# A change to a kernel

A Trainium2 kernel in raw Bass. Each change is traced through the code before it is run; then its result is given, and at the end why.

## The inputs

From the reference program:

~~~python
D_MODEL = 1024
BATCH = 1
SEQ = 256
DEPTH = 2
N_A = DEPTH // 2
N_B = DEPTH - N_A
FOX_HEADS = 16
FOX_HEAD_DIM = D_MODEL // FOX_HEADS
DIFF_HEADS = 8
DIFF_HEAD_DIM = D_MODEL // (2 * DIFF_HEADS)
DIFF_V_DIM = 2 * DIFF_HEAD_DIM
N_EXPERTS = 16
N_GROUPS = 4
EXPERTS_PER_GROUP = N_EXPERTS // N_GROUPS
TOP_K = 2
D_EXPERT = 512
Q_BLOCK = 128
DEEPNORM_ALPHA = (2 * DEPTH) ** 0.25
DEEPNORM_BETA = (8 * DEPTH) ** -0.25
LN_EPS = 1e-5
NEG_INF = -1e30
kernel_name = "yoco_fox_diffattn_grouped_moe_deepnorm_adaln"
_drawn_inputs = setup_inputs
def setup_inputs(seed: int = 0) -> dict:
    key = jax.random.key(seed)
    keys = jax.random.split(key, 32)
    f32 = jnp.float32
    D = D_MODEL
    kd = DIFF_HEADS * DIFF_HEAD_DIM
    def normal(i, shape, scale):
        return scale * jax.random.normal(keys[i], shape, f32)
    x = normal(0, (BATCH, SEQ, D), 1.0)
    c = normal(1, (BATCH, D), 1.0)
    ada_w = normal(2, (DEPTH, D, 6 * D), 0.5 * D ** -0.5)
    ada_b = normal(3, (DEPTH, 6 * D), 0.02)
    ln_attn_g = 1.0 + normal(4, (DEPTH, D), 0.02)
    ln_attn_b = normal(5, (DEPTH, D), 0.02)
    ln_ffn_g = 1.0 + normal(6, (DEPTH, D), 0.02)
    ln_ffn_b = normal(7, (DEPTH, D), 0.02)
    fox_w_in = jnp.concatenate([
        normal(8, (N_A, D, 2 * D), D ** -0.5),
        normal(9, (N_A, D, D), DEEPNORM_BETA * D ** -0.5),
        normal(10, (N_A, D, FOX_HEADS), D ** -0.5),
    ], axis=-1)
    fox_b_f = 3.0 + normal(11, (N_A, FOX_HEADS), 1.0)
    fox_w_o = normal(12, (N_A, D, D), DEEPNORM_BETA * D ** -0.5)
    kv_ada_w = normal(13, (D, 2 * D), 0.5 * D ** -0.5)
    kv_ada_b = normal(14, (2 * D,), 0.02)
    kv_w = jnp.concatenate([
        normal(15, (D, 2 * kd), D ** -0.5),
        normal(16, (D, DIFF_HEADS * DIFF_V_DIM), DEEPNORM_BETA * D ** -0.5),
    ], axis=-1)
    diff_w_q = normal(17, (N_B, D, 2 * kd), D ** -0.5)
    diff_lambda = normal(18, (N_B, 4, DIFF_HEAD_DIM), 0.1)
    diff_norm_g = 1.0 + normal(19, (N_B, DIFF_V_DIM), 0.02)
    diff_w_o = normal(20, (N_B, DIFF_HEADS * DIFF_V_DIM, D), DEEPNORM_BETA * D ** -0.5)
    router_w = normal(21, (D, N_EXPERTS), D ** -0.5)
    router_b = normal(22, (N_EXPERTS,), 0.01)
    moe_w_gate = normal(23, (DEPTH, N_EXPERTS, D, D_EXPERT), D ** -0.5)
    moe_w_up = normal(24, (DEPTH, N_EXPERTS, D, D_EXPERT), D ** -0.5)
    moe_w_down = normal(25, (DEPTH, N_EXPERTS, D_EXPERT, D), DEEPNORM_BETA * D_EXPERT ** -0.5)
    return {"x": x, "c": c, "ada_w": ada_w, "ada_b": ada_b,
            "ln_attn_g": ln_attn_g, "ln_attn_b": ln_attn_b, "ln_ffn_g": ln_ffn_g, "ln_ffn_b": ln_ffn_b,
            "fox_w_in": fox_w_in, "fox_b_f": fox_b_f, "fox_w_o": fox_w_o,
            "kv_ada_w": kv_ada_w, "kv_ada_b": kv_ada_b, "kv_w": kv_w,
            "diff_w_q": diff_w_q, "diff_lambda": diff_lambda, "diff_norm_g": diff_norm_g, "diff_w_o": diff_w_o,
            "router_w": router_w, "router_b": router_b,
            "moe_w_gate": moe_w_gate, "moe_w_up": moe_w_up, "moe_w_down": moe_w_down}
def setup_inputs(seed=0):
    import zlib
    import numpy as np
    out = dict(_drawn_inputs(seed))
    spreads = {}
    factors = {'kv_ada_b': 3.612, 'diff_norm_g': 8.0}
    for name, (base, spread) in spreads.items():
        noise = np.random.default_rng([zlib.crc32(name.encode()), seed]).standard_normal(out[name].shape)
        drawn = base * np.exp(spread * noise) if base else spread * noise
        out[name] = __import__('jax').numpy.asarray(drawn.astype(out[name].dtype))
    for name, factor in factors.items():
        out[name] = (out[name] * factor).astype(out[name].dtype)
    return out
~~~

## The kernel

This version passes the check below. Parts that the changes do not touch are left out, as marked.

~~~python
import math
from contextlib import ExitStack
import concourse.bass as bass
from concourse import mybir
ALU = mybir.AluOpType
ACT = mybir.ActivationFunctionType
AX = mybir.AxisListType
F32 = mybir.dt.float32
I32 = mybir.dt.int32
P = 128
RING = 6
CAP = 64
BIG = 1e30
FAR = 1e33
def build(nc, x, x_t, cols_in, ada_w, ada_b, ln_attn_g, ln_attn_b, ln_ffn_g, ln_ffn_b, fox_w_in, fox_w_f, fox_w_o,
# ... lines 16 to 18 left out
    _, S, D = x.shape
    NE = router_b.shape[0]
# ... lines 21 to 23 left out
    KC = D // P
    NB = S // P
# ... lines 26 to 31 left out
    ROUNDS = (S - CAP) // OCAP
# ... lines 33 to 37 left out
    N_K, N_V, N_Q, N_WO, N_MOE = [[], []], [[], []], [[], []], [[], []], []
    pieces = []
    def ada(gi, *quarters):
        which, group = ((0, 0), (0, 1), (0, 2), (1, 0), (2, 0), (2, 1), (2, 2))[gi]
# ... lines 42 to 63 left out
    cols(N_WO[0], fox_w_o, 0, 0, 1)
# ... lines 65 to 72 left out
    cols(N_Q[1], diff_w_q, 0, 0)
    ada(6, 2, 3)
    cols(N_Q[1], diff_w_q, 0, 1)
# ... lines 76 to 94 stand in the diff
    SH = [(0, 0), (1, 1), (3, 0), (4, 0), (5, 1)]
    M_NORM = (None, 0, 1, 1, 2)
    GATE = [(1, 0), (2, 1), (5, 0), (6, 1)]
# ... lines 98 to 104 stand in the diff
            return ctx.enter_context(nc.sbuf_tensor(name, shape, dt))
        def sem(name):
            return ctx.enter_context(nc.semaphore(name))
        ring = sb("ring", [P, RING, 4096])
        stream = sb("stream", [P, 2 * NB, D])
        xres, h = stream[:, 0:NB, :], stream[:, NB:2 * NB, :]
        hT = sb("hT", [P, KC, S])
# ... lines 112 to 114 left out
        gbc = sb("gbc", [P, 2, D])
        spare = sb("spare", [P, 8, 512])
        lnw = spare[:, 0:4, :].rearrange("p (a c) n -> p a (c n)", a=2)
# ... lines 118 to 124 left out
        ident = sb("ident", [P, P])
        ones = sb("ones", [P, P])
        before = sb("before", [P, P])
# ... lines 128 to 140 left out
        fold = sb("fold", [P, 2, 512])
# ... lines 142 to 156 left out
        ps = ctx.enter_context(nc.psum_tensor("ps", [P, 8, 512], F32))
        taken = [0]
        def part(rowcount, *shape):
            n = math.prod(shape)
            a = arena[0:rowcount, taken[0]:taken[0] + n]
            taken[0] += n
            assert taken[0] <= ARENA
            names = "abc"[:len(shape)]
            if len(shape) == 1:
                return a
            return a.rearrange(f"p ({' '.join(names)}) -> p {' '.join(names)}",
                               **{names[i]: shape[i] for i in range(1, len(shape))})
# ... lines 169 to 183 left out
        oT = [acc[:, :, :].rearrange("p a (c s) -> p (a c) s", s=S), hT]
        o_rows = acc[:, :, :].rearrange("p (b a) n -> p b (a n)", b=NB)
        fT = fold[:, 0, 0:S]
        fz = fold[0:FROWS, :, :].rearrange("p a (b s) -> p (a b) s", s=S)
        taken[0] = 0
        xsT = part(P, KC, NSLOT + CAP)
        gu = part(P, 2, FE)
        sg = part(P, 2, 4, CAP)
        aT = part(P, 2, 4 * CAP)
        y = part(P, D)
        put = part(P, NB, 2 * CAP)
        putT = part(P, S)
        opos = part(P, NB)
        oput = fold[:, 1, S:S + NB * P].rearrange("p (b s) -> p b s", b=NB)
# ... lines 198 to 203 stand in the diff
        lT = fold[:, 0, 0:S]
        hcols = h[:, :, :].rearrange("p b d -> p (b d)").rearrange("p (k s) -> p k s", k=KC)
# ... lines 206 to 208 left out
        hflat = hT[:, :, :].rearrange("p k s -> p (k s)")
# ... lines 210 to 217 stand in the diff
        small_in = sem("small_in")
# ... lines 219 to 228 left out
        xn_r = sem("xn_r")
# ... lines 230 to 234 left out
        mod_row = sem("mod_row")
        gate_mm = sem("gate_mm")
        y_mm = sem("y_mm")
        ht_mm = sem("ht_mm")
        ht_ready = [sem("ht_ready_act"), sem("ht_ready_dve")]
# ... lines 240 to 243 left out
        f_steps = sem("f_steps")
# ... lines 245 to 247 left out
        wo_r = sem("wo_r")
# ... lines 249 to 266 left out
        r_std = sem("r_std")
        x_ready = sem("x_ready")
# ... lines 269 to 293 left out
        o_pe = sem("o_pe")
        o_act = sem("o_act")
        o_dve = sem("o_dve")
# ... lines 297 to 299 left out
        def slot(n):
            return SLOT[n]
        def room(n):
            if SLOT[n] < RING:
                return ring[:, SLOT[n], :]
            if SLOT[n] == RING:
                return spare[:, :, :].rearrange("p a n -> p (a n)")
            return stream[:, :, :].rearrange("p b d -> p (b d)")
# ... lines 308 to 314 stand in the diff
            def __init__(self, eng, s):
                self.eng, self.sem, self.n = eng, s, 0
            def __call__(self, ins):
                ins.then_inc(self.sem, 1)
                self.n += 1
                self.eng.wait_ge(self.sem, self.n)
        def turned_bank(b, k):
            return ps[:, 4 + 2 * b + k // 4, (k % 4) * P:(k % 4 + 1) * P]
        def modulation(m, k):
            return modc[:, m, 0, k:k + 1], modc[:, m, 1, k:k + 1]
        def ada_cols(gi, v=None):
            lo = COLS_ADA + 2 * KC * gi
            return colb[:, lo:lo + 2 * KC] if v is None else colb[:, lo + KC * v:lo + KC * (v + 1)]
        def ln_cols(norm, which):
            lo = COLS_LN + KC * (2 * norm + which)
# ... lines 330 to 342 stand in the diff
            w = wcols(n)
            for k in ks:
                if k == 0:
                    ins = alu.tensor_scalar(dst, w[:, 0, :], csig[:, 0:1], None, ALU.mult)
                else:
                    ins = alu.scalar_tensor_tensor(out=dst, in0=w[:, k, :], scalar=csig[:, k:k + 1], in1=dst,
                                                   op0=ALU.mult, op1=ALU.add)
                if k < KC - 1:
                    chain(ins)
                else:
                    ins.then_inc(used[slot(n)], 1)
        SMALL = 4
        UNITS0 = 8 + 1 + 4
# ... lines 356 to 373 left out
        def unit_filled(eng, u):
            kind, val = pj_done[u]
            if kind == "pj_mm":
                eng.wait_ge(pj_mm, val)
            else:
                spent(eng, val)
        def q_filled(eng, l, c):
            if c % 4 == 3:
                spent(eng, N_Q[l][c // 4])
            else:
                eng.wait_ge(q_mm, 6 * l + 3 * (c // 4) + c % 4 + 1)
# ... lines 385 to 388 left out
        def proj_units(l):
            first = (GATE_UNIT + 1, UNITS0 + 8)[l]
            us = [(UNITS0 * l + u, "k", kT[:, u, :]) for u in range(8)]
# ... lines 392 to 394 left out
            return us
# ... lines 396 to 402 stand in the diff
            def expert_loads(l):
                for i in range(PAIRS):
                    for j in range(6):
# ... lines 406 to 411 stand in the diff
                            sp.wait_ge(x_ready, NB * (2 * l + 1))
                        if 6 * i + j == RING + 1:
                            sp.wait_ge(res_mm, l + 1)
                        sp.dma_start(room(n), w[l, e]).then_inc(full[SLOT[n]], 16)
            def gate_bias(norm):
                lo = 2 * D + 3 * D * (norm % 2)
                sp.dma_start(gbc[:, norm % 2, :], ada_b[norm // 2, lo:lo + D].partition_broadcast(P)
                             ).then_inc(gb_in[norm % 2], 16)
            def norm_rows(norm):
                if norm % 2:
                    sp.wait_ge(used[RING], SLOT[:N_MOE[norm // 2] + 3 * NE].count(RING))
                for i, w in enumerate(((ln_attn_g, ln_attn_b), (ln_ffn_g, ln_ffn_b))[norm % 2]):
                    sp.dma_start(lnw[:, i, :], w[norm // 2, :].partition_broadcast(P)).then_inc(lw_in, 16)
            sp.dma_start(colb[:, :], cols_in[:, :]).then_inc(c_in, 16)
            for n in range(N_MOE[0]):
                if n == 2:
                    sp.dma_start(hcols, x_t[:, :, :]).then_inc(x_in, 16)
                if n == N_V[0][1]:
                    for b in range(NB):
# ... lines 431 to 438 stand in the diff
            expert_loads(0)
            sp.wait_ge(xn_r, 4)
            gate_bias(2)
            for n in range(N_MOE[0] + 3 * NE, N_MOE[1]):
                if n == N_ADA[5][0]:
                    sp.wait_ge(x_ready, NB)
                    norm_rows(1)
# ... lines 446 to 453 stand in the diff
            norm_rows(3)
            for b in range(NB):
                sp.wait_ge(x_ready, 3 * NB + b + 1)
                sp.dma_start(out[0, b * P:(b + 1) * P, :], h[:, b, :]).then_inc(stored, 16)
            sp.wait_ge(stored, 16 * NB)
        @block.gpsimd
        def _(pool):
            link = Chain(pool, pch)
            g = nc.gpsimd
            link(g.memset(ident[:, :], 0.0))
            g.affine_select(out=ident[:, :], in_=ident[:, :], compare_op=ALU.not_equal, fill=1.0, base=0,
# ... lines 465 to 495 left out
            def gained(norm):
                pool.wait_ge(lw_in, 32 * (norm + 1))
                pool.wait_ge(xn_r, 4 * (norm + 1))
                for b in (1, 0):
                    link(g.tensor_tensor(xres[:, b, :], h[:, b, :], lnw[:, 0, :], ALU.mult))
                    g.tensor_tensor(xres[:, b, :], xres[:, b, :], lnw[:, 1, :], ALU.add).then_inc(x_ready, 1)
# ... lines 502 to 504 left out
            def windows(l):
                def overflow(i, j):
# ... lines 507 to 509 left out
                    with pool.If(n > 0):
                        pool.wait_ge(over_tab, l + 1)
                        o0 = pool.value_load(tabw[0:1, 0, bass.ds(e, 1)], min_val=0, max_val=S)
                        with pool.Fori(b, b + n) as r:
# ... lines 514 to 516 left out
                            at = nc.s_assert_within((r - b) * NE + e, 0, ROUNDS * NE - 1)
# ... lines 518 to 520 left out
                            pool.wait_ge(o_pe, r * 5 + 1)
# ... lines 522 to 560 left out
        def _(act):
# ... lines 562 to 569 left out
            def modulated(out, in_, m, k):
                g_, b_ = modulation(m, k)
                return a.activation(out, in_, ACT.Identity, scale=g_, bias=b_)
            def first_turned(half):
                act.wait_ge(x_in, 16)
                act.wait_ge(cols_r, half + 1)
                for k in range(4 * half, 4 * half + 4, 2):
                    modulated(hT[:, k, :], hcols[:, k, :], 0, k).then_inc(ht_ready[0], 1)
            for half in range(2):
                spent(act, N_ADA[0][2 * half])
                a.activation(parts[:, 2 * half, :], ps[:, 2 * half, :], ACT.Copy).then_inc(part_ev[0], 1)
                first_turned(half)
            def mod_row_out(gi):
                for n in N_ADA[gi]:
                    spent(act, n)
                a.activation(mrow[:, MROW[gi], :], ps[:, mod_bank(gi), :], ACT.Copy).then_inc(mod_row, 1)
            def turned(m):
# ... lines 587 to 596 stand in the diff
                act.wait_ge(x_ready, NB * (M_NORM[m] + 1))
                for b in range(NB):
                    for k in range(4):
                        modulated(hcols[:, k, b * P:(b + 1) * P], turned_bank(b, k), m, k).then_inc(ht_ready[0], 1)
# ... lines 601 to 638 left out
            def heads_turned(q, bank):
                act.wait_ge(ot_mm, q + 1)
                a.activation(hT[:, 2 * q:2 * q + 2, :].rearrange("p a b -> p (a b)"), ps[:, bank, :],
# ... lines 642 to 645 left out
            def experts(l):
                def overflow(i, j):
                    n = act.value_load(tabn[0:1, bass.ds(i * 2 + j, 1)], min_val=0, max_val=ROUNDS)
                    b = act.value_load(tabb[0:1, bass.ds(i * 2 + j, 1)], min_val=0, max_val=2 * NE * ROUNDS)
                    with act.If(n > 0):
# ... lines 651 to 657 stand in the diff
                    act.wait_ge(ga_mm, KC * l + k + 1)
                    modulated(xsT[:, k, 0:NSLOT], ps[:, gather_bank(k), :], (1, 4)[l], k).then_inc(xs_ev[0], 1)
                act.wait_ge(tab, l + 1)
                for i in range(PAIRS):
# ... lines 662 to 664 left out
                    spent(act, n0 + 1)
# ... lines 666 to 689 left out
            turned(1)
            router_exp(0)
# ... lines 692 to 697 stand in the diff
            turned_again(3)
            for (u, kind, dst) in us[8:]:
# ... lines 700 to 726 left out
        def _(dve):
# ... lines 728 to 738 left out
            d.tensor_copy(crep[:, :, :], csig[:, :].unsqueeze(2).broadcast_to([P, KC, 32])).then_inc(csil, 1)
# ... lines 740 to 742 left out
            d.tensor_reduce(strips[:, :], ident[:, 0:P:32], AX.X, ALU.add).then_inc(strips_r, 1)
# ... lines 744 to 752 left out
            d.tensor_scalar(identa[:, :], ident[:, :], ALPHA, None, ALU.mult).then_inc(strips_r, 1)
            def modulated(out, in_, m, k):
                g_, b_ = modulation(m, k)
                return d.tensor_scalar(out, in_, g_, b_, ALU.mult, ALU.add)
# ... lines 757 to 760 left out
            def mod_rows(gi):
                dve.wait_ge(mod_mm, SUMS[gi])
                d.tensor_copy(mrow[:, MROW[gi], :], ps[:, mod_bank(gi), :]).then_inc(mod_row, 1)
            def mod_cols(gi, bank):
                dve.wait_ge(mt_mm, gi)
                turned_ = ps[:, bank, :].rearrange("p (k j r) -> p j k r", k=4, j=4)[:, :, :, 0]
                cols_ = ada_cols(gi).rearrange("p (j k) -> p j k", j=4)
                d.tensor_tensor(cols_, cols_, turned_, ALU.add).then_inc(mc_r, 1)
                dve.wait_ge(mc_r, gi)
            def gate_row(norm, bank):
                dve.wait_ge(gate_mm, norm + 1)
                dve.wait_ge(gb_in[norm % 2], 16 * (norm // 2 + 1))
                d.scalar_tensor_tensor(out=gbc[:, norm % 2, :],
                                       in0=ps[:, bank:bank + 2, :].rearrange("p a b -> p (a b)"), scalar=1.0,
                                       in1=gbc[:, norm % 2, :], op0=ALU.add, op1=ALU.add).then_inc(gr_r, 1)
                dve.wait_ge(gr_r, norm + 1)
            def fold_cols(m):
                g_, b_ = modc[:, m, 0, :], modc[:, m, 1, :]
                link(d.tensor_tensor(g_, ln_cols(M_NORM[m], 0), ada_cols(*SC[m]), ALU.mult))
                link(d.tensor_tensor(b_, ln_cols(M_NORM[m], 1), ada_cols(*SC[m]), ALU.mult))
                d.tensor_tensor(b_, b_, ada_cols(*SH[m]), ALU.add).then_inc(cols_r, 1)
                dve.wait_ge(cols_r, m + 2)
            def first_cols(half):
                lo = 4 * half
                for which, (gi, v_) in enumerate((SC[0], SH[0])):
                    at = 2 * half + which
                    dve.wait_ge(col_mm, at + 1)
                    ins = d.tensor_tensor(modc[:, 0, which, lo:lo + 4], ps[:, 4 + at, 0:4],
                                          ada_cols(gi, v_)[:, lo:lo + 4], ALU.add)
                    if which:
                        ins.then_inc(cols_r, 1)
                        dve.wait_ge(cols_r, half + 1)
                    else:
                        link(ins)
            def first_turned(half):
                dve.wait_ge(x_in, 16)
# ... lines 797 to 807 stand in the diff
                    for k in range(4, KC):
                        modulated(hcols[:, k, b * P:(b + 1) * P], turned_bank(b, k), m, k).then_inc(ht_ready[1], 1)
# ... lines 810 to 815 left out
            def forget_gate():
# ... lines 817 to 821 left out
                d.tensor_copy(ncum[0:FROWS, 0:P], ncum[0:FROWS, P:2 * P]).then_inc(f_steps, 1)
# ... lines 823 to 840 left out
            def pair_out(p):
                dve.wait_ge(pv_mm, p + 1)
                d.tensor_copy(oT[0][:, p, :], ps[:, 6, 0:S]).then_inc(o_ev, 1)
            def head_out(hd):
                dve.wait_ge(o_pow, hd + 1)
                d.tensor_tensor(o_rows[:, :, hd * P:(hd + 1) * P],
                                ps[:, 5 + hd % 2, 0:S].rearrange("p (b n) -> p b n", b=NB),
                                ss[:, hd, 2, :].unsqueeze(2).broadcast_to([P, NB, P]), ALU.mult).then_inc(o_ev, 1)
            def heads_turned(q, bank):
                dve.wait_ge(ot_mm, q + 1)
                d.tensor_scalar(hT[:, 2 * q:2 * q + 2, :].rearrange("p a b -> p (a b)"), ps[:, bank, :],
                                normg, None, ALU.mult).then_inc(ot_ev[1], 1)
# ... lines 853 to 859 stand in the diff
                dve.wait_ge(ex, 2 * (HF + 2 * hd + 2))
                t = 2 * (hd % 2)
                link(d.reciprocal(rr[:, t + 1, :], rs[:, t + 1, :]))
                link(d.scalar_tensor_tensor(out=rr[:, t, :], in0=rr[:, t + 1, :], scalar=lam2[:, 0:1], in1=rs[:, t, :],
                                            op0=ALU.mult, op1=ALU.mult))
                for q, (lo, hi) in enumerate(((0, P), (P, 3 * P))):
# ... lines 866 to 872 left out
            def norm_sums(norm, b, s_):
                half = slice(512 * s_, 512 * s_ + 512)
# ... lines 875 to 889 left out
            def last_normed(norm, b):
# ... lines 891 to 894 left out
                d.scalar_tensor_tensor(out=h[:, b, :], in0=h[:, b, :], scalar=st[:, 8 + b:9 + b], in1=lnw[:, 1, :],
                                       op0=ALU.mult, op1=ALU.add).then_inc(x_ready, 1)
# ... lines 897 to 904 left out
            def post_norm(norm):
                if norm:
                    dve.wait_ge(x_ready, NB * norm)
# ... lines 908 to 936 left out
            def route(l):
# ... lines 938 to 947 left out
                d.tensor_tensor(t3(0), lgt, mxr.unsqueeze(2).broadcast_to([P, NB, NE]), ALU.subtract).then_inc(rt_dve, 1)
# ... lines 949 to 1020 left out
            def experts(l):
# ... lines 1022 to 1034 left out
                def gated(out, lo, bank, done):
                    for q, part_ in enumerate((slice(0, CAP), slice(CAP, P))):
                        half = slice(512 * q, 512 * q + 512)
                        d.tensor_tensor(out[lo:lo + CAP, half], ps[part_, bank, :], gbc[part_, 1, half],
                                        ALU.mult).then_inc(done, 1)
                def overflow(i, j):
                    e = i * 2 + j
                    d.tensor_scalar(opos[:, :].unsqueeze(2), pos[:, :, bass.ds(e, 1)], float(OCAP - CAP), None,
                                    ALU.add).then_inc(o_pos, 1)
                    dve.wait_ge(o_pos, i * 2 + (NE * l + j + 1))
                    n = dve.value_load(tabn[0:1, bass.ds(e, 1)], min_val=0, max_val=ROUNDS)
# ... lines 1046 to 1059 stand in the diff
                            d.tensor_tensor(osg[:, :, :], osg[:, :, :], gt[:, :, 0:OCAP], ALU.mult).then_inc(o_dve, 1)
                            dve.wait_ge(o_dve, k + 5)
# ... lines 1062 to 1075 stand in the diff
                    overflow(i, 0)
                    put_pair(i)
# ... lines 1078 to 1083 left out
                    spent(dve, n0 + 4)
                    gated(y, 0, 4, y_ev[0])
                    spent(dve, n0 + 5)
# ... lines 1087 to 1094 left out
            for t in range(2):
                link(d.tensor_tensor(lamt[:, :], lamin[:, 2 * t, :], lamin[:, 2 * t + 1, :], ALU.mult))
                ins = d.tensor_reduce(lam2[:, t:t + 1], lamt[:, :], AX.X, ALU.add)
                if t == 0:
                    link(ins)
                else:
                    ins.then_inc(lam_r, 1)
# ... lines 1102 to 1140 left out
            mod_cols(2, 4)
            gate_row(1, 5)
            fold_cols(1)
            post_norm(0)
            turned(1)
            route(0)
            fold_cols(2)
# ... lines 1148 to 1158 stand in the diff
            share(5, 3)
            for (u, kind, dst) in us[8:10]:
# ... lines 1161 to 1166 left out
            mod_cols(5, 4)
# ... lines 1168 to 1207 left out
        def _(pe):
            t = nc.tensor
            def mod_product(gi, ks=range(KC)):
                ns = N_ADA[gi]
                for n in ns:
                    landed(pe, n)
                for k in ks:
                    for j, n in enumerate(ns):
                        mm = t.matmul(ps[32 * j:32 * j + 32, mod_bank(gi), :], crep[:, k, :], wcols(n)[:, k, :],
                                      start=(k == 0), stop=(k == KC - 1))
                        if k == KC - 1:
                            mm.then_inc(used[slot(n)], 1)
            def mod_sum(gi, quarters=range(4)):
                for j in quarters:
# ... lines 1222 to 1228 stand in the diff
                    mm = t.matmul(ps[32 * j:32 * j + 32, mod_bank(gi), :], ones[:, 0:32], acc[:, j, :],
                                  start=True, stop=True)
                mm.then_inc(mod_mm, 1)
            def idle_work(n, bank):
                for _ in range(n):
                    t.matmul(ps[:, bank, 0:3 * P], ones[:, :], maskf[:, :], start=True, stop=True)
            def first_modulation():
                pe.wait_ge(consts, 10)
                idle_work(3, 0)
                pe.wait_ge(strips_r, 3)
                pe.wait_ge(csil, 2)
                for at, n in enumerate(N_ADA[0]):
# ... lines 1241 to 1245 left out
                    mm.then_inc(used[slot(n)], 1)
                    pe.wait_ge(part_ev[at % 2], at // 2 + 1)
# ... lines 1248 to 1251 left out
                    if at < 3:
                        idle_work((4, 6, 3)[at], at + 1)
            def turn_mod(gi, bank):
                pe.wait_ge(mod_row, gi)
                for kk in range(4):
                    mm = t.transpose(ps[:, bank, kk * P:(kk + 1) * P], mrow[:, MROW[gi], kk * P:(kk + 1) * P], ident[:, :])
                mm.then_inc(mt_mm, 1)
            def spread_gate(norm, bank):
                gi, v_ = GATE[norm]
                pe.wait_ge(mod_row, gi)
                for q in range(2):
                    mm = t.matmul(ps[:, bank + q, :], sel(32 * (2 * v_ + q)), mrow[:, MROW[gi], :], start=True, stop=True)
# ... lines 1264 to 1287 stand in the diff
                if u >= 4 and u - UNITS0 not in (0, 1, 2, 3):
                    if u - 4 == GATE_UNIT:
                        pe.wait_ge(f_steps, 1)
                    else:
                        pe.wait_ge(pj_ev[u % 2], pj_even(u - 3) if u % 2 == 0 else pj_odd(u - 3))
            def turned_units(u, ns, src):
# ... lines 1294 to 1299 stand in the diff
                                          start=(k == 0), stop=(k == KC - 1))
                        mm.then_inc(used[slot(piece)] if cc == 3 else pj_mm, 1)
                        u += 1
                return u
            def natural_units(u, ns):
                for piece in ns:
                    landed(pe, piece)
                    for b in range(NB):
                        unit_free(u)
                        for k in range(KC):
                            mm = t.matmul(ps[:, u % 4, :], hT[:, k, b * P:(b + 1) * P], wcols(piece)[:, k, :],
                                          start=(k == 0), stop=(k == KC - 1))
                        mm.then_inc(used[slot(piece)] if b == 1 else pj_mm, 1)
                        u += 1
                return u
            def query_unit(l, c, src):
# ... lines 1316 to 1318 left out
                at = PAIRS_H * l + c
                if at:
                    pe.wait_ge(q_ev, at)
                pe.wait_ge(mod_row, (1, 5 if c < 5 else 6)[l])
# ... lines 1323 to 1325 left out
                mm.then_inc(used[slot(n)] if c % 4 == 3 else q_mm, 1)
            def scores(G, chunk, forgetting):
# ... lines 1328 to 1330 left out
                rows = [slice(0, 64), slice(64, P)]
# ... lines 1332 to 1355 left out
            def fox_values(p):
# ... lines 1357 to 1360 left out
                else:
                    pe.wait_ge(mod_row, 2)
# ... lines 1363 to 1381 left out
            def turn_heads(q, bank=7):
# ... lines 1383 to 1389 left out
                for k in (2 * q, 2 * q + 1):
                    for b in range(NB):
                        o = (k % 2) * S + b * P
                        mm = t.transpose(ps[:, bank, o:o + P], o_rows[:, b, k * P:(k + 1) * P], ident[:, :])
                mm.then_inc(ot_mm, 1)
# ... lines 1395 to 1401 stand in the diff
                        mm.then_inc(y_mm, 1)
                    if b == 1:
                        mm.then_inc(used[slot(n)], 1)
            def out_weights(l, count):
                pe.wait_ge(wo_r, 4 * l + count)
            def scored(G):
                pe.wait_ge(mx, 4 * (G + 1))
            def route(l):
                m = (1, 4)[l]
                if l == 0:
                    mod_product(3, range(2, 4))
# ... lines 1413 to 1433 left out
                at = 64
                t.matmul(ps[:, 1, at:at + NB * NE], before[:, :], both, start=True, stop=True)
                t.matmul(ps[:, 1, at + NB * NE:at + 2 * NB * NE], ones[:, :], both, start=True, stop=True).then_inc(rt_mm, 1)
# ... lines 1437 to 1440 left out
            def residual(l, b):
                pe.wait_ge(x_ready, 2 * NB * l + 2 - b)
# ... lines 1443 to 1449 left out
            def experts(l):
                def gather():
                    def part_(k, b):
# ... lines 1453 to 1460 left out
                    for k in range(KC):
# ... lines 1462 to 1464 left out
                        part_(k, 1).then_inc(ga_mm, 1)
# ... lines 1466 to 1497 left out
                def overflow(i, j):
                    n = pe.value_load(tabn[0:1, bass.ds(i * 2 + j, 1)], min_val=0, max_val=ROUNDS)
# ... lines 1500 to 1523 stand in the diff
                                                  start=False, stop=True, skip_group_check=True)
                            mm.then_inc(o_pe, 1)
# ... lines 1526 to 1528 left out
                for i in range(PAIRS):
# ... lines 1530 to 1542 left out
                    gate_up(i, 1, lambda k: xw[:, 1, k, 0:CAP], 5, (0,)).then_inc(used[slot(n0)], 1)
                    gate_up(i, 1, lambda k: xw[:, 1, k, 0:CAP], 5, (1,)).then_inc(used[slot(n0 + 1)], 1)
# ... lines 1545 to 1551 left out
                    add_back(0, 0, putT, y).then_inc(used[slot(n0 + 2)], 1)
                    add_back(0, 1, putT, y).then_inc(used[slot(n0 + 3)], 1)
# ... lines 1554 to 1561 left out
                    down(i, 0, lambda f: aT[:, 0, f * CAP:(f + 1) * CAP], 4).then_inc(used[slot(n0 + 4)], 1)
# ... lines 1563 to 1568 left out
                    down(i, 1, lambda f: aT[:, 1, f * CAP:(f + 1) * CAP], 5).then_inc(used[slot(n0 + 5)], 1)
# ... lines 1570 to 1594 left out
            pe.wait_ge(pj_ev[0], pj_even(UNITS0))
            pe.wait_ge(pj_ev[1], pj_odd(UNITS0))
            pe.wait_ge(f_steps, 1)
# ... lines 1598 to 1627 left out
            turn_mod(2, 4)
# ... lines 1629 to 1632 left out
            turn_stream(0)
            route(0)
# ... lines 1635 to 1641 stand in the diff
            u = natural_units(u, N_V[1][1:])
            stream_turned(3)
            turn_mod(5, 4)
# ... lines 1645 to 1647 left out
            pe.wait_ge(pj_ev[0], pj_even(2 * UNITS0 - 1))
            pe.wait_ge(pj_ev[1], pj_odd(2 * UNITS0 - 1))
# ... lines 1650 to 1701 left out
def _laid_out(np, a):
    def column_pieces(w):
        rows, cols = w.shape
        return w.reshape(rows // P, P, cols // 512, 512).transpose(2, 1, 0, 3).reshape(cols // 512, P, -1)
    def row_pieces(w):
        n, e, rows, cols = w.shape
# ... lines 1708 to 1739 left out
def kernel(**inputs):
# ... lines 1741 to 1747 left out
    for name in _INS:
        a = _np.ascontiguousarray(laid[name])
        arrays[f"in_{name}_dram"] = a
        args.append(nc.dram_tensor(f"in_{name}_dram", a.shape, _mybir.dt.from_np(a.dtype), kind="ExternalInput").ap())
    for i, (shape, dtype) in enumerate(_OUTS):
        dt = _mybir.dt.from_np(_np.dtype(dtype))
        args.append(nc.dram_tensor(f"out_{i}_dram", shape, dt, kind="ExternalOutput").ap())
# ... lines 1755 to 1757 left out
~~~

## The check

Each version is built for the chip and then run in the instruction-level simulator with its race detector on. The run must end, and the outputs must be finite and agree with the reference within bounds. A version can fail by a data race, a semaphore race, a deadlock, NaN or inf, wrong values, a read of memory that it has not written, or a refusal by the build. The simulator fills memory that was never written with NaN and refuses most reads of bytes that still belong to an earlier tile. The race detector takes semaphore waits and drains, with what follows from them, as order. Queue order serves between TensorE's matmuls and transposes, except in the row-tile case below; on another engine it does not order a compute instruction's write after an earlier compute instruction's read, whatever the distance. It also counts as data races, when nothing orders them, two engines on one PSUM bank and 32-partition quadrant, reads included; two matmuls from different row tiles of one tiling mode into one bank and quadrant; and two Pool instructions in which different Q7 cores both read or both write the same 16 partitions, the cores being counted from each operand's start partition. A wait on an engine's compute instruction covers its earlier compute instructions. Most reads of SBUF or PSUM bytes last written under another tensor's name are refused, padding included.

## Change 1, to the kernel above

~~~diff
--- before.py
+++ after.py
@@ -76,19 +76,21 @@
     cols(N_WO[1], diff_w_o, 0, 0, 1)
     experts_pieces()
     SPARES = 2
+    HALVES = RING + SPARES
     SLOT, TURN = [], []
-    turns, free = [0] * (RING + SPARES), list(range(RING))
+    turns, free = [0] * (RING + SPARES + 1), list(range(RING))
     for n in range(len(pieces)):
         for l, first in enumerate(N_MOE):
             if n == first + RING:
                 free = [RING + i for i in range(SPARES)] + free
             if n == first + 3 * NE - (0, SPARES)[l]:
                 free = [s for s in free if s < RING]
-        s = free.pop(0)
+        s = HALVES if n in (N_WO[0][1], N_WO[1][1]) else free.pop(0)
         SLOT.append(s)
         TURN.append(turns[s])
         turns[s] += 1
-        free.append(s)
+        if s != HALVES:
+            free.append(s)
     COLS_C, COLS_ADA, COLS_LN, COLS_NORMG, COLS_BF = 0, KC, KC + 7 * 2 * KC, KC + 7 * 2 * KC + 8 * KC, KC + 7 * 2 * KC + 8 * KC + 1
     NCOLS = COLS_BF + 1
     SC = [(0, 1), (2, 0), (3, 1), (4, 1), (6, 0)]
@@ -98,7 +100,7 @@
     MROW = {1: 0, 2: 1, 3: 0, 4: 2, 5: 0, 6: 1}
     PAIRS_H = HF // 2
     FROWS = 64 + PAIRS_H
-    HT_N = (4, 12, 20, 28, 36)
+    HT_N = ((4, 4), (16, 8), (28, 12), (36, 20), (48, 24))
     ARENA = 9690
     with ExitStack() as ctx:
         def sb(name, shape, dt=F32):
@@ -198,6 +200,7 @@
         osg = fold[:, 0, 0:4 * OCAP].rearrange("p (c s) -> p c s", c=4)
         oaT = fold[:, 0, 4 * OCAP:8 * OCAP]
         oy = part(P, 512)
+        gate_halves = part(P, 512)
         oputT = fold[:, 1, 0:S]
         slots = oy[:, 0:NSLOT]
         pick = gu
@@ -210,8 +213,8 @@
         xw = hflat.rearrange("p (j k s) -> p j k s", j=2, k=KC)
         oxw = mrow[:, 0, :].rearrange("p (k s) -> p k s", k=KC)
         ogu = mrow[:, 1, :]
-        full = [sem(f"full{i}") for i in range(RING + SPARES)]
-        used = [sem(f"used{i}") for i in range(RING + SPARES)]
+        full = [sem(f"full{i}") for i in range(RING + SPARES + 1)]
+        used = [sem(f"used{i}") for i in range(RING + SPARES + 1)]
         res_mm = sem("res_mm")
         x_in = sem("x_in")
         c_in = sem("c_in")
@@ -308,7 +311,7 @@
         def gather_bank(k):
             return (6, 7, 4, 5)[k % 4]
         def landed(eng, n):
-            eng.wait_ge(full[SLOT[n]], 16 * (TURN[n] + 1))
+            eng.wait_ge(full[SLOT[n]], (32 if SLOT[n] == HALVES else 16) * (TURN[n] + 1))
         def spent(eng, n):
             eng.wait_ge(used[SLOT[n]], TURN[n] + 1)
         class Chain:
@@ -330,13 +333,19 @@
             return colb[:, lo:lo + KC]
         def wcols(n):
             return room(n).rearrange("p (k n) -> p k n", k=KC)
+        def half_piece(q):
+            return (lnw[:, :, :], h[:, :, :])[q].rearrange("p a n -> p (a n)")
+        def out_rows(n, q):
+            if SLOT[n] == HALVES:
+                return half_piece(q).rearrange("p (k n) -> p k n", k=KC // 2)
+            return wcols(n)[:, 4 * q:4 * q + 4, :]
         def wdown(n):
             return room(n).rearrange("p (k n) -> p k n", k=4)
         def sel(rowno):
             return ident[:, rowno:rowno + 1].broadcast_to([P, P])
         SUMS = {1: 1, 2: 2, 5: 3, 6: 4}
         def mod_bank(gi):
-            return {2: 6, 3: 0}.get(gi, 7)
+            return {2: 6, 3: 0, 4: 0}.get(gi, 7)
         def weigh(eng, alu, chain, gi, j, dst, ks):
             n = N_ADA[gi][j]
             landed(eng, n)
@@ -396,7 +405,17 @@
         block = ctx.enter_context(nc.Block())
         @block.sync
         def _(sp):
+            def load_halves(n):
+                for q in range(2):
+                    sp.dma_start(half_piece(q), pieces[n][:, 2048 * q:2048 * q + 2048]).then_inc(full[HALVES], 16)
             def load(n):
+                if SLOT[n] == HALVES:
+                    for s_ in range(2):
+                        sp.wait_ge(ht_ready[s_], HT_N[0][s_])
+                    if n == N_WO[1][1]:
+                        sp.wait_ge(x_ready, 2 * NB)
+                        spent(sp, N_Q[1][1])
+                    return load_halves(n)
                 if TURN[n]:
                     sp.wait_ge(used[SLOT[n]], TURN[n])
                 sp.dma_start(room(n), pieces[n]).then_inc(full[slot(n)], 16)
@@ -406,6 +425,9 @@
                         n = N_MOE[l] + 6 * i + j
                         e = 2 * i + (j // 2 if j < 4 else j - 4)
                         w = (moe_w_gate, moe_w_up, moe_w_down)[j % 2 if j < 4 else 2]
+                        if 6 * i + j == 3:
+                            spent(sp, N_WO[l][1])
+                            norm_rows(2 * l)
                         if TURN[n]:
                             sp.wait_ge(used[SLOT[n]], TURN[n])
                         if 6 * i + j == RING:
@@ -431,8 +453,6 @@
                         sp.dma_start(xres[:, b, :], x[0, b * P:(b + 1) * P, :]).then_inc(xr_in, 16)
                     gate_bias(0)
                     gate_bias(1)
-                if n == N_WO[0][0]:
-                    norm_rows(0)
                 if 2 <= n < RING:
                     landed(sp, n - 2)
                 load(n)
@@ -446,8 +466,6 @@
                 if n == N_WO[1][0]:
                     sp.wait_ge(xn_r, 8)
                     gate_bias(3)
-                    sp.wait_ge(x_ready, 2 * NB)
-                    norm_rows(2)
                 load(n)
             expert_loads(1)
             sp.wait_ge(x_ready, 3 * NB)
@@ -587,10 +605,9 @@
                 norm = M_NORM[m]
                 act.wait_ge(cols_r, m + 2)
                 for b in range(NB):
-                    if m == 2 and b:
-                        mod_row_out(4)
-                    act.wait_ge(ht_mm, 4 * norm + 2 * b + 1)
-                    for k in range(4):
+                    for k in range(KC if b == 0 else 4):
+                        if k % 4 == 0:
+                            act.wait_ge(ht_mm, 4 * norm + 2 * b + k // 4 + 1)
                         modulated(hT[:, k, b * P:(b + 1) * P], turned_bank(b, k), m, k).then_inc(ht_ready[0], 1)
             def turned_again(m):
                 act.wait_ge(cols_r, m + 2)
@@ -651,7 +668,7 @@
                         with act.Fori(b, b + n) as g:
                             act.wait_ge(o_pe, g * 5 + 1)
                             a.activation(ogu, ps[:, 6, :], ACT.Copy).then_inc(o_act, 1)
-                            act.wait_ge(o_pe, g * 5 + 2)
+                            act.wait_ge(o_pe, g * 5 + 3)
                             gt = ps[:, 6, 0:8 * OCAP].rearrange("p (c s) -> p c s", c=4)
                             a.activation(osg[:, :, :], gt[:, :, 0:OCAP], ACT.Sigmoid).then_inc(o_act, 1)
                 for k in range(0, KC, 2):
@@ -692,6 +709,7 @@
             mod_row_out(3)
             experts(0)
             turned(2)
+            mod_row_out(4)
             us = proj_units(1)
             for (u, kind, dst) in us[:8]:
                 unit_out(u, dst, kind)
@@ -797,11 +815,9 @@
                 for k in range(4 * half + 1, 4 * half + 4, 2):
                     modulated(hT[:, k, :], hcols[:, k, :], 0, k).then_inc(ht_ready[1], 1)
             def turned(m):
-                norm = M_NORM[m]
-                for b in range(NB):
-                    dve.wait_ge(ht_mm, 4 * norm + 2 * b + 2)
-                    for k in range(4, KC):
-                        modulated(hT[:, k, b * P:(b + 1) * P], turned_bank(b, k), m, k).then_inc(ht_ready[1], 1)
+                dve.wait_ge(ht_mm, 4 * M_NORM[m] + 4)
+                for k in range(4, KC):
+                    modulated(hT[:, k, P:2 * P], turned_bank(1, k), m, k).then_inc(ht_ready[1], 1)
             def turned_again(m):
                 dve.wait_ge(x_ready, NB * (M_NORM[m] + 1))
                 for b in range(NB):
@@ -853,7 +869,7 @@
             def gate_weights(l, s_, q):
                 n = N_WO[l][s_]
                 landed(dve, n)
-                w = wcols(n)[:, 4 * q:4 * q + 4, :]
+                w = out_rows(n, q)
                 d.tensor_tensor(w, w, gbc[:, 0, 512 * s_:512 * s_ + 512].unsqueeze(1).broadcast_to([P, 4, 512]),
                                 ALU.mult).then_inc(wo_r, 1)
             def diff_norm(hd):
@@ -1046,14 +1062,14 @@
                     b0 = dve.value_load(tabb[0:1, bass.ds(e, 1)], min_val=0, max_val=2 * NE * ROUNDS)
                     with dve.If(n > 0):
                         with dve.Fori(b0, b0 + n) as g:
-                            k = g * 8
+                            k = g * 7
                             d.tensor_scalar(opos[:, :], opos[:, :], -float(OCAP), None, ALU.add).then_inc(o_dve, 1)
                             dve.wait_ge(o_dve, k + 1)
                             for b in range(NB):
                                 d.tensor_scalar(oput[:, b, :].rearrange("p (s e) -> p s e", s=4),
                                                 lane[:, 0:OCAP].unsqueeze(1).broadcast_to([P, 4, OCAP]), opos[:, b:b + 1],
                                                 gate[:, b, bass.ds(e, 1)], ALU.is_equal, ALU.mult).then_inc(o_dve, 1)
-                            dve.wait_ge(o_pe, g * 5 + 3)
+                            dve.wait_ge(o_pe, g * 5 + 2)
                             d.tensor_copy(oputT, ps[:, 7, 0:S]).then_inc(o_dve, 1)
                             dve.wait_ge(o_act, g * 2 + 2)
                             gt = ps[:, 6, 0:8 * OCAP].rearrange("p (c s) -> p c s", c=4)
@@ -1062,14 +1078,14 @@
                             d.tensor_tensor(oaT.rearrange("p (c s) -> p c s", c=4), osg[:, :, :],
                                             gt[:, :, OCAP:2 * OCAP], ALU.mult).then_inc(o_dve, 1)
                             dve.wait_ge(o_pe, g * 5 + 4)
-                            for q, rows in enumerate((slice(0, 64), slice(64, P))):
-                                d.tensor_tensor(oy[rows, :], ps[rows, 7, :], gbc[rows, 1, 512 * q:512 * q + 512],
-                                                ALU.mult).then_inc(o_dve, 1)
+                            d.tensor_tensor(oy, ps[:, 7, :], gate_halves, ALU.mult).then_inc(o_dve, 1)
                             dve.wait_ge(o_pe, g * 5 + 5)
                 for k in range(1, KC, 2):
                     dve.wait_ge(ga_mm, KC * l + k + 1)
                     modulated(xsT[:, k, 0:NSLOT], ps[:, gather_bank(k), :], (1, 4)[l], k).then_inc(xs_ev[1], 1)
                 overflow_tables(l)
+                for q, rows in enumerate((slice(0, 64), slice(64, P))):
+                    link(d.tensor_copy(gate_halves[rows, :], gbc[rows, 1, 512 * q:512 * q + 512]))
                 for i in range(PAIRS):
                     n0 = N_MOE[l] + 6 * i
                     q = i + 8 * l
@@ -1148,11 +1164,12 @@
             experts(0)
             post_norm(1)
             turned(2)
-            mod_cols(4, 0)
-            fold_cols(3)
             us = proj_units(1)
             for (u, kind, dst) in us[:8]:
                 unit_out(u, dst, kind)
+                if u == UNITS0:
+                    mod_cols(4, 0)
+                    fold_cols(3)
                 if (u - UNITS0) in (1, 3, 5):
                     share(5, (u - UNITS0) // 2)
             turned_again(3)
@@ -1222,7 +1239,7 @@
                     spent(pe, N_ADA[gi][j])
                 if gi == 5:
                     for s_ in range(2):
-                        pe.wait_ge(ht_ready[s_], HT_N[3])
+                        pe.wait_ge(ht_ready[s_], HT_N[3][s_])
                 elif gi == 6:
                     pe.wait_ge(q_ev, PAIRS_H + 5)
                 for j in quarters:
@@ -1264,24 +1281,24 @@
                 mm.then_inc(gate_mm, 1)
             def turn_stream(norm):
                 if norm == 1:
-                    mod_product(4, range(0, 5))
+                    idle_work(3, 7)
                 for b in range(NB):
                     if b and norm == 0:
                         mod_product(3, range(0, 2))
                     if b and norm == 1:
-                        mod_product(4, range(5, KC))
+                        mod_product(4, range(0, 3))
                     if b and norm == 2:
                         zeroed((0, 1, 0))
                     for s_ in range(2):
                         pe.wait_ge(xn_r, 4 * norm + 2 * b + s_ + 1)
-                        if norm == 1 and b and s_:
-                            pe.wait_ge(mod_row, 4)
                         for k in range(4 * s_, 4 * s_ + 4):
                             mm = t.transpose(turned_bank(b, k), h[:, b, k * P:(k + 1) * P], ident[:, :])
                         mm.then_inc(ht_mm, 1)
+                if norm == 1:
+                    mod_product(4, range(3, KC))
             def stream_turned(m):
                 for s_ in range(2):
-                    pe.wait_ge(ht_ready[s_], HT_N[m])
+                    pe.wait_ge(ht_ready[s_], HT_N[m][s_])
             def unit_free(u):
                 if u == UNITS0 + 3:
                     pe.wait_ge(mc_r, 4)
@@ -1294,6 +1311,8 @@
                 for piece in ns:
                     landed(pe, piece)
                     for cc in range(4):
+                        if u == UNITS0 + 1:
+                            turn_mod(4, 0)
                         unit_free(u)
                         for k in range(KC):
                             mm = t.matmul(ps[:, u % 4, 0:S], wcols(piece)[:, k, cc * P:(cc + 1) * P], src[:, k, :],
@@ -1395,7 +1414,7 @@
             def out_part(l, b, s_, ks):
                 n = N_WO[l][s_]
                 for k in ks:
-                    mm = t.matmul(ps[:, 2 * b + s_, :], oT[l][:, k, b * P:(b + 1) * P], wcols(n)[:, k, :],
+                    mm = t.matmul(ps[:, 2 * b + s_, :], oT[l][:, k, b * P:(b + 1) * P], out_rows(n, k // 4)[:, k % 4, :],
                                   start=(k == 0), stop=(k == KC - 1))
                 if KC - 1 in ks:
                     if b == 0 and s_ == 1:
@@ -1500,24 +1519,24 @@
                     b = pe.value_load(tabb[0:1, bass.ds(i * 2 + j, 1)], min_val=0, max_val=2 * NE * ROUNDS)
                     with pe.If(n > 0):
                         with pe.Fori(b, b + n) as g:
-                            k = g * 8
+                            k = g * 7
                             pe.wait_ge(o_win, g + 1)
                             landed(pe, N_MOE[l] + 6 * i + 2 * j)
                             landed(pe, N_MOE[l] + 6 * i + 2 * j + 1)
                             gate_up_strips(i, j).then_inc(o_pe, 1)
+                            pe.wait_ge(o_dve, k + 3)
+                            for bb in range(NB):
+                                mm = t.transpose(ps[:, 7, bb * P:(bb + 1) * P], oput[:, bb, :], ident[:, :])
+                            mm.then_inc(o_pe, 1)
                             pe.wait_ge(o_act, g * 2 + 1)
-                            pe.wait_ge(o_dve, k + 3)
                             for q in range(4):
                                 mm = t.matmul(ps[:, 6, q * 2 * OCAP:(q + 1) * 2 * OCAP], ogu[:, q * P:(q + 1) * P],
                                               fold_strips[:, :], start=True, stop=True)
                             mm.then_inc(o_pe, 1)
-                            for bb in range(NB):
-                                mm = t.transpose(ps[:, 7, bb * P:(bb + 1) * P], oput[:, bb, :], ident[:, :])
-                            mm.then_inc(o_pe, 1)
                             pe.wait_ge(o_dve, k + 6)
                             landed(pe, N_MOE[l] + 6 * i + 4 + j)
                             down_strips(i, j).then_inc(o_pe, 1)
-                            pe.wait_ge(o_dve, k + 8)
+                            pe.wait_ge(o_dve, k + 7)
                             for bb in range(NB):
                                 for q, rows in enumerate((slice(0, 64), slice(64, P))):
                                     mm = t.matmul(ps[:, 2 * bb + q, :], oputT[rows, bb * P:(bb + 1) * P], oy[rows, :],
@@ -1635,7 +1654,6 @@
             experts(0)
             turn_stream(1)
             stream_turned(2)
-            turn_mod(4, 0)
             u = turned_units(UNITS0, N_K[1], hT)
             u = natural_units(u, N_V[1][:1])
             mod_sum(5)
~~~

### Trace

**1. Hunks in order.**
- The slot allocator gains slot 8, `HALVES`, which takes only `N_WO[0][1]` and `N_WO[1][1]`. `HT_N` becomes pairs. The arena gains `gate_halves`. `full` and `used` grow by one.
- `landed` counts 32 per turn on slot 8. `half_piece` and `out_rows` view `lnw` and `h`. `mod_bank(4)` becomes 0.
- Sync: `load_halves` is added, and `norm_rows(0)` and `norm_rows(2)` move into `expert_loads` at piece 3.
- ACT `turned` takes all of b=0 and half of b=1, and DVE takes the rest. `mod_row_out(4)` moves after `turned(2)`.
- Overflow: the PE transposes move ahead of the fold, `o_dve` counts 7 per trip, and `oy` is one instruction.
- DVE `mod_cols(4, 0)` and `fold_cols(3)` move into the unit loop.
- PE: `turn_stream(1)` now runs `idle_work(3, 7)` and `mod_product(4)` on bank 0, and `turn_mod(4, 0)` moves before unit 14. `out_part` uses `out_rows`.

**2. Slots.** RING=6 and SPARES=2, so spare is slot 6, stream is slot 7 and halves is slot 8; the lists have 9 entries. Slot 8 never enters `free`. At `first + RING` the pops give 6 and then 7, as `expert_loads` expects. `room` would return the stream for slot 8, but the printed `gate_weights` and `out_part` call `out_rows`, which tests slot 8 first.

**3. Views and counts.** `lnw` is [P,2,1024] and `h` is [P,2,1024], each 2048 per partition, and each is rearranged as 4×512. The two DMAs move columns 0:2048 and 2048:4096. Each adds 16, so `landed` waits for 32 and then 64. The second turn follows `spent(sp, N_WO[0][1])` on the same queue, so increments of different turns cannot mix.

**4. Are the old contents of `h` and `lnw` finished with?**
- Layer 0: `hcols` is read by `first_turned`. ACT adds two per half, total 4, and DVE does the same. The sync queue waits (4, 4).
- Layer 1: `x_ready` at 4 means `gained(1)` has read `h` and `lnw`. The query source `hcols` ends at `spent(sp, N_Q[1][1])`, whose increment comes from c=7.
- Queries need no piece later than this load, so no cycle forms.

**5. Moved `norm_rows`.** `spent(sp, N_WO[l][1])` comes from b=1, s_=1, after the piece's PE reads, so the new rows cannot overwrite weights. Could expert pieces 0 to 2 wait on a slot freed only after `lnw` is needed? The printed use of these rows is `gained` (and `last_normed` at the end). The printed PE order `turn_stream(0)`, `route(0)`, `experts(0)` waits on `xn_r`, and `fold_cols` takes its gain from `colb`. The ADA pieces spent in `route` do not need `lnw`, so the circle stays open.

**6. Does the norm write `h` while PE still reads weights there?** `h[:, 0, :]` holds rows k=4,5 and `h[:, 1, :]` rows k=6,7. `out_part` increments `y_mm` at b=0, s_=1, and `used` at b=1. If DVE wrote `h[:, 0, :]` after `y_mm` alone, the b=1, s_=1 matmuls could still be reading it. Whether `norm_sums` writes `h`, and what is awaited before the first write, is in left-out lines. A sums-first order would wait for `used` of both pieces before any write to `h`. The printed lines show neither, so this remains the main risk.

**7. `ht_ready` totals.** The start is (4,4). `turned(1)`: ACT 8+4=12 and DVE 4, giving (16,8). `turned(2)` gives (28,12). `turned_again(3)` adds 8 and 8, giving (36,20). `turned(4)` gives (48,24). All match `HT_N`. ACT waits `ht_mm` at +1, +2 and +3, and DVE at +4. Every hT block is written once.

**8. PSUM in the turns.** ACT reads banks 4, 5 and 6, and DVE reads bank 7. DVE's `turned_again` later reads bank 5. Could ACT still be there? DVE first passes `unit_out` for l=1 units, which PE issues after `stream_turned(2)`, so ACT has reached 28. The PSUM page makes even two reads of one bank and quadrant collide; this wait separates them.

**9. Bank 0.** `mod_product(4, range(0, 3))` starts at b=1, after PE passed `xn_r` 5 and 6, the normalised b=0. The block-0 sums are in banks 0 and 1, and norm 0 uses bank 0 for `mod_product(3)` at the same point. The k ranges are 0..2 and 3..7, so start and stop occur once per column tile. ACT reads bank 0 in `mod_row_out(4)` after four `spent` waits. `turn_mod(4, 0)` waits `mod_row` 4 before overwriting bank 0.

**10. Unit interleave.** UNITS0=13. Unit 13 uses bank 1, then `turn_mod(4, 0)` runs, units 14 and 15 use banks 2 and 3, and unit 16 uses bank 0. `unit_free(16)` waits `mc_r` 4, given by `mod_cols(4, 0)`, which DVE reaches after unit 13. Its `mt_mm` was issued before unit 14. `fold_cols(3)` raises `cols_r` to 5, which ACT's `turned_again(3)` awaits. There is no cycle.

**11. Overflow trip g.** PE `o_pe`: gate 1, transpose 2, fold 3, down 4, add 5. DVE `o_dve`: opos 1, oput 2 and 3, oputT 4, osg 5, oaT 6, oy 7. For g=0, PE waits 3, 6 and 7; for g=1 it waits 10, 13 and 14. ACT's second wait moves to 5g+3 and DVE's oputT wait to 5g+2. DVE reads bank 6 only after `o_act` 2g+2. Bank 7 is rewritten by down after `o_dve` k+6, which covers the oputT copy. Earlier DVE uses of bank 7 are covered by k+3; any earlier ACT use in `experts` is in lines left out.

**12. `gate_halves`.** The arena sum is 4608+1024+512+512+1024+256+256+2+512+512 = 9218, taking NSLOT as 512 from the full-bank copy into `xsT`. It is under 9690. The two `tensor_copy` writes are each linked, so the later DVE read is ordered. The second layer's write follows `o_pe` 5g+5, and PE gave that after waiting k+7. `oy` reads one PSUM tensor and one SBUF tensor, which VectorE allows. Partitions 64 and up take gate columns 512 to 1023, as the two old instructions did.

**13. `idle_work(3, 7)`.** It writes the bank the old `mod_product(4, range(0, 5))` wrote at the same point, and PE's own transposes follow it. The overflow's bank 7 reads were awaited through k+7.

**14. Weighing.** Every printed count, bank and slot closes. The riskiest new access is PE's read of weights in `h` beside the following norm's writes. Reuse of the buffer for loads is closed by the `spent` and `x_ready` waits, while the norm side depends on unseen lines. With no demonstrated fault the forecast is a pass, with a data race on `h` as the alternative.

Verdict before the run: it passes the check (chance of passing: 62 in 100).

### Result

The version failed with a data race.

~~~text
RaceCondition: Single-core race (core 0)
WRITE(stream) without proper synchronization with prior op READ(stream) which is PE instruction #410, but this WRITE is only synchronized with PE instructions through #409.
Prior Instruction I-11557 :  PE Matmult out=[dt.float32@ps_set+1536:[[4096, 128], [1, 512]]] in=[dt.float32@stream_set+2048:[[4096, 128], [1, 512]], dt.float32@spare_set+3200:[[4096, 128], [1, 128]]] start_tensor_calc=False stop_tensor_calc=False tile_size=(128, 128) tile_position=(0, 0) 
Current Instruction I-7924 : DVE TensorScalarPtr wait:S[r_std]>=1 out=[dt.float32@stream_set+2048:[[4096, 128], [1, 512]]] in=[dt.float32@stream_set:[[4096, 128], [1, 512]], dt.float32@mv_set:[[4, 128], [1, 1]], dt.float32@st_set+8:[[16, 128], [1, 1]]] op0=AluOpType.subtract reverse0=False op1=AluOpType.mult reverse1=False apply_transpose=False is_tensor_scalar_addr=False is_scalar_tensor_tensor=False is_tensor_tensor_scan=False negate_second_output=False  update:S[xn_r]++1
  F
~~~

## Trying a fix

Step 6 found this. PE #410 reads `stream_set+2048`, weight row k=4, into bank 3, so b=1, s_=1; the DVE instruction adding to `xn_r` overwrites `h[:, 0, 0:512]`. `post_norm` must wait for `used` of `N_WO[l][1]` first, in both layers.

~~~diff
--- before.py
+++ after.py
@@ -920,4 +920,6 @@
                     spent(dve, N_WO[l][s_])
             def post_norm(norm):
+                if norm % 2 == 0:
+                    spent(dve, N_WO[norm // 2][1])
                 if norm:
                     dve.wait_ge(x_ready, NB * norm)
~~~

The wait covers PE's last b=1, s_=1 matmul, hence every earlier read of the halves in `h` and `lnw`, for norms 0 and 2. It needs counts 1 and 2 on `used[HALVES]`, all from PE, so no count mixes. The new risk is a deadlock if PE's b=1 products need something from inside `post_norm`; separate banks make that unlikely. A second hidden race remains possible, so a pass is likely but not sure. Chance of passing: 77 in 100.

The patched version passed the check.

The patched version passed: it ran without a race or deadlock, but was not run on a chip. The patch cures the fault and keeps the new buffer for both layers. It gives up the overlap of `post_norm`'s early work with the block 1 products, likely more order than the writes to `h` need. Norm 2's wait was not tested alone. That no deadlock was likely rested on left-out lines; the run found none.

## Why change 1 failed

Rule, from the check and the message: a write on one engine needs a wait that covers the earlier read on another. Block 0 needs only the b=0 sums, for which `out_part` signals `y_mm`; only `used` marks the end of block 1's reads. Where DVE waits for `y_mm` is in left-out lines; the message shows only that the waits before this write reach PE #409 and not the read in #410. Before the change this piece lay in a ring slot, so no norm wrote over it.

The overview page calls unsynchronised access by two engines a real hazard, so a chip could multiply overwritten weights; the timing was not run.

The trace in hindsight. Step 6 found the pair: "the b=1, s_=1 matmuls could still be reading it". It then supposed that a sums-first order "would wait for `used` of both pieces before any write to `h`", which nothing in the lines printed for the trace supports.

The printed code pointed the other way. `out_part` increments `y_mm` only under `b == 0 and s_ == 1`, separately from `used` at `b == 1`; such a signal serves a consumer that starts block 0 before block 1 is summed. `turn_stream` waits `4 * norm + 2 * b + s_ + 1` on `xn_r`, so block 0 of `h` is written first. Step 9 used that order ("the normalised b=0") without carrying it back to step 6.

Step 4 looked only at the old contents of `h` at load time, not at its next writer. Step 14's "no demonstrated fault" set aside the right suspicion. The patched version supplies at the head of `post_norm` the wait that step 6 had only supposed.

To carry over. When weights are parked in a buffer that a later stage writes block by block, check that each write is ordered after the last read of the weights in the bytes it overwrites, by the products of every block and not just by that block's own sums.
